# A change to a kernel

A Trainium2 kernel in raw Bass. Each change is traced through the code before it is run; then its result is given, and at the end why.

## The inputs

From the reference program:

~~~python
D_MODEL = 1024
BATCH = 1
SEQ = 1024
DEPTH = 1
DEC_BATCH = 8
DEC_SEQ = 4
PAST_LEN = 2048
PAGE_SIZE = 128
DH = 64
NSA_H = 8
NSA_KVH = 2
NSA_R = NSA_H // NSA_KVH
CMP_L = 32
CMP_S = 16
CMP_HID = 128
SEL_L = 64
SEL_N = 16
WIN = 512
SSD_H = 8
SSD_P = 64
SSD_INNER = SSD_H * SSD_P
SSD_G = 2
SSD_N = 64
SSD_CONV = 4
SSD_CONV_DIM = SSD_INNER + 2 * SSD_G * SSD_N
SSD_CHUNK = 128
DIL_PAIRS = ((128, 1), (512, 4), (2048, 16))
DIL_HG = 4
DIL_H = DIL_HG * len(DIL_PAIRS)
MEM_LEN = 256
MEM_H = 4
MEM_DH = 64
D_FF = 2816
FFN_CONV = 3
Q_BLOCK = 128
EPS = 1e-6
NEG = -1.0e30
FORCE_BONUS = 1.0e4
IN_SIZES = (NSA_H * DH, 6 * NSA_KVH * DH, 3 * NSA_H, SSD_INNER, SSD_CONV_DIM, SSD_H, 3 * DIL_H * DH, 3 * D_MODEL)
IN_COLS = sum(IN_SIZES)
kernel_name = 'hybrid_nsa_ssd_dilated_decoder_step'
~~~

The reference program's inputs, by name, type and shape:

~~~text
x_prompt: float32 [1, 1024, 1024]
x_sample: float32 [8, 4, 1024]
cache_nsa_kv: float32 [1, 160, 128, 4, 2, 64]
cache_nsa_win: float32 [1, 8, 512, 2, 2, 64]
state_ssm: float32 [1, 8, 8, 64, 64]
state_ssd_conv: float32 [1, 8, 3, 768]
cache_dil_w128: float32 [1, 8, 128, 2, 4, 64]
cache_dil_w512: float32 [1, 8, 512, 2, 4, 64]
cache_dil_w2048: float32 [1, 8, 2048, 2, 4, 64]
cache_mem_kv: float32 [1, 8, 256, 2, 4, 64]
state_ffn_conv: float32 [1, 8, 2, 5632]
page_table: int32 [8, 16]
mem_prompt: float32 [1, 256, 1024]
norm_g: float32 [1, 6, 1024]
w_in: float32 [1, 1024, 7968]
nsa_pe: float32 [1, 2, 32, 64]
nsa_cmp_w1: float32 [1, 2, 2048, 128]
nsa_cmp_w2: float32 [1, 2, 128, 64]
ssd_conv_w: float32 [1, 4, 768]
ssd_conv_b: float32 [1, 768]
ssd_dt_bias: float32 [1, 8]
ssd_a_log: float32 [1, 8]
ssd_d: float32 [1, 8]
ssd_norm_g: float32 [1, 512]
w_br_a: float32 [1, 512, 1024]
w_br_b: float32 [1, 512, 1024]
w_br_c: float32 [1, 256, 1024]
w_out: float32 [1, 1024, 1024]
mem_norm_g: float32 [1, 1024]
w_mq: float32 [1, 1024, 256]
w_mkv: float32 [1, 1024, 512]
w_mo: float32 [1, 256, 1024]
ffn_w_up: float32 [1, 1024, 5632]
ffn_conv_w: float32 [1, 3, 5632]
ffn_conv_b: float32 [1, 5632]
ffn_w_down: float32 [1, 2816, 1024]
~~~

## The kernel

This version passes the check below. Parts that the changes do not touch are left out, as marked.

~~~python
from contextlib import ExitStack
import numpy as np
import concourse.bass as bass
from concourse import mybir
F32 = mybir.dt.float32
I32 = mybir.dt.int32
ALU = mybir.AluOpType
ACT = mybir.ActivationFunctionType
AX = mybir.AxisListType
P = 128
D = 1024
DK = D // P
SEQ = 1024
PT = SEQ // P
DB, DT = 8, 4
NS = DB * DT
TOK = SEQ + NS
TILES = [(t * P, P) for t in range(PT)] + [(SEQ, NS)]
PAST = 2048
# ... lines 20 to 22 left out
NSA_H, KVH, NSA_R = 8, 2, 4
CMP_L, CMP_S, HID = 32, 16, 128
SEL_L, SEL_N = 64, 16
WIN = 512
SH, SP, SG, SN = 8, 64, 2, 64
# ... lines 28 to 31 left out
DG = 4
DILH = DG * len(DIL)
MEM = 256
DFF = 2816
FFK = DFF // P
# ... lines 37 to 70 left out
    def sb(self, name, shape, dt=F32):
        return self.stack.enter_context(self.nc.sbuf_tensor(f"{self.name}_{name}", shape, dt))
    def ps(self, name, shape):
        return self.stack.enter_context(self.nc.psum_tensor(f"{self.name}_{name}", shape, F32))
    def sem(self, name):
        self.sems.append(self.nc.alloc_semaphore(f"{self.name}_{name}"))
        return self.sems[-1]
def stand(eng, aside):
    eng.sem_inc(aside, 1)
# ... lines 80 to 84 left out
        self.pe, self.act, self.dve, self.pool, self.sp = pe, act, dve, pool, sp
# ... lines 86 to 114 left out
class Dense:
    RING = 4
    def __init__(self, nc, st, u_T, ins, proj, graw, parts):
        self.u_T, self.proj, self.graw, self.parts = u_T, proj, graw, parts
# ... lines 119 to 121 left out
        self.ps = [st.ps(f"ps{i}", [P, 512]) for i in range(2)]
        self.w_in = [st.sem("w0_in"), st.sem("w1_in")]
        self.product = st.sem("product")
# ... lines 125 to 165 left out
    def lane(self, n_units, on_act=(0,)):
        lo, hi = self.taken, self.taken + n_units
# ... lines 168 to 231 left out
        ps = [st.ps(f"ps{i}", [P, 4, P]) for i in range(4)]
# ... lines 233 to 297 left out
def cache_moves(ins, proj, outs):
# ... lines 299 to 323 left out
    kept = []
    kept.append((outs["dil2048_prompt"][0, 0, 0:PAST - SEQ].rearrange("(p a) s h d -> p (a s h d)", p=P), ins["k_pad"]))
    for name, w in (("nsa_win", WIN),) + tuple((f"dil{w}", w) for w, _ in DIL):
# ... lines 327 to 329 left out
        row = s.shape[1] // w
# ... lines 331 to 340 left out
def attention_lane(nc, st, rounds, n_tables, scale_table, ident, transfers, outs=2):
# ... lines 342 to 350 left out
    after = {first_task[i] - 1: i for i in range(1, len(rounds))}
# ... lines 352 to 372 left out
    S = [st.ps(f"S{i}", [P, 512]) for i in range(2)]
    T = [st.ps(f"T{i}", [P, 4, P]) for i in range(2)]
    O = [st.ps(f"O{i}", [P, 512]) for i in range(outs)]
# ... lines 376 to 538 left out
def nsa_prompt_lane(nc, st, ins, proj, kc_T, vc, oa_T, ident):
# ... lines 540 to 561 left out
    S = [st.ps(f"S{g}", [P, 512]) for g in range(KVH)]
    T = [st.ps(f"T{i}", [P, 4, P]) for i in range(2)]
    O = [st.ps(f"O{i}", [P, P]) for i in range(2)]
# ... lines 565 to 575 left out
    def units(i):
# ... lines 577 to 583 left out
        out, width = [], 512
        for part in sel + win + [("cmp", 0, n_cmp(i), TX + 8 * (PT - 1 - i), CX, 4)]:
            m = part[2] - part[1]
            if width + m > 512:
                out.append([])
                width = 0
# ... lines 590 to 595 left out
    def blocks(i):
# ... lines 597 to 599 left out
        both = sel + win
# ... lines 601 to 615 left out
    def pe_program(pe):
# ... lines 617 to 641 left out
        def values(s, j):
            group, last = group0[s] + j, n_groups(s) - 1
# ... lines 644 to 718 left out
    def dve_program(dve):
# ... lines 720 to 744 left out
        def weight(s):
            r, i = steps[s]
            dve.wait_ge(exped, 6 * (s + 1))
            gate = eg[:, i, :].rearrange("p (g x) -> p g x", g=KVH)[:, :, 3 * r:3 * r + 3]
# ... lines 749 to 835 left out
def dil_prompt_lane(nc, st, ins, proj, o_dil, ident):
# ... lines 837 to 847 left out
    def folded(ap, d):
        if d == 1:
            return [(slice(0, P), slice(0, PT), ap.rearrange("(t p) c -> p t c", p=P))]
        per = SEQ // d
# ... lines 852 to 861 left out
    def ready(n):
# ... lines 863 to 884 left out
        rounds.append(dict(preps=preps, tasks=tasks, ready=ready(n)))
# ... lines 886 to 895 left out
        for raw, which in ((k_raw[:, s], 1), (q_raw[:, s], 0), (v[:, s, 1:PT + 1], 2)):
# ... lines 897 to 902 left out
        for ps, ts, rows in folded(o_dil[g, 0:SEQ, pair], d):
# ... lines 904 to 922 left out
    return attention_lane(nc, st, rounds, DILH, scale_table, ident, transfers, outs=1)
def compress_lane(nc, st, ins, proj, kc_T, vc, ident):
# ... lines 925 to 929 left out
    packed = st.sb("packed", [P, 2, 2 * KVH, CMP_S * DH])
# ... lines 931 to 936 left out
    gate = st.sb("gate", [P, 2, KVH, P])
# ... lines 938 to 940 left out
    T = [st.ps(f"T{i}", [P, 4, P]) for i in range(2)]
    H = [st.ps(f"H{i}", [P, KVH, P]) for i in range(2)]
    O = [st.ps(f"O{i}", [P, P]) for i in range(2)]
# ... lines 944 to 946 left out
    hidden, gated, acted = st.sem("hidden"), st.sem("gated"), st.sem("acted")
# ... lines 948 to 985 left out
    def pool_program(pool):
        def pack(n):
            m, slot = size(n)[0], n % 2
            pool.wait_ge(rows_in[slot], landed(n))
            if n >= 2:
                pool.wait_ge(turned, 8 * (n - 1))
            pool.tensor_copy(packed[0:m, slot].rearrange("p h (l d) -> p l h d", d=DH),
                             rows[0:m, slot].rearrange("p l (h d) -> p l h d", d=DH)).then_inc(packs, 1)
# ... lines 994 to 1108 left out
def ssd(nc, ins, outs, proj, y_b, ident, beside):
    NH2 = SH // SG
    CH = PT
    IDX = dict(dA=0, nac=8, eac=16, dt=24, wend=32, dec=40)
    NSM = 44
    with Stage(nc, "ssd") as st:
# ... lines 1115 to 1148 left out
        state = st.sb("state", [P, NH2 * SP])
# ... lines 1150 to 1154 left out
        R = [st.ps(f"R{i}", [P, NH2, P]) for i in range(2)]
# ... lines 1156 to 1161 left out
        def col(name, c=None):
            lo = IDX[name]
# ... lines 1164 to 1293 left out
        def cs(m, slot, name):
            lo = IDX[name]
            return cur[0:m, slot, lo:lo + (NH2 if name == "dec" else SH)]
        def convolve(eng, n, slot, m, c0, c1, sem):
            x = x4[0:m, slot, :, c0:c1]
            eng.wait_ge(x_in[slot], x_count(n, slot))
            eng.tensor_tensor(x, x, cw[0:m, :, c0:c1], ALU.mult).then_inc(sem, 1)
            eng.wait_ge(sem, n * 4 + 1)
            eng.tensor_tensor(x[:, 0:4:2], x[:, 0:4:2], x[:, 1:4:2], ALU.add).then_inc(sem, 1)
            eng.wait_ge(sem, n * 4 + 2)
            eng.tensor_tensor(x[:, 0], x[:, 0], x[:, 2], ALU.add).then_inc(sem, 1)
            eng.wait_ge(sem, n * 4 + 3)
            eng.tensor_tensor(x[:, 0], x[:, 0], cb[0:m, c0:c1], ALU.add).then_inc(sem, 1)
# ... lines 1307 to 1599 left out
        last = Lane(DB + 2, last_pe, last_act, last_dve, None, last_sp)
        together(nc, (setup, 0.03, 0.12), (front, 0.13, 0.7), (scan, 0.205, 0.7), (last, 0.91, 0.09), *beside)
def nsa_sample_lane(nc, st, ins, proj, kc_T, vc, o_cmp, o_sel, o_win, ident):
    NB, BS = 2, DB // 2
# ... lines 1604 to 1608 left out
    width = c_new + DT
# ... lines 1610 to 1630 left out
    T = [st.ps(f"T{i}", [P, 4, P]) for i in range(2)]
    S = [st.ps(f"S{i}", [P, 512]) for i in range(2)]
    I = st.ps("I", [P, P])
    O = st.ps("O", [P, 3, P])
# ... lines 1635 to 1648 left out
    NSTEP = 3 + 4 + 1 + 2 * (SEL_N // 8) + 1 + 2 + 1
# ... lines 1650 to 1734 left out
    def copy(dve, g, pairs):
        dve.wait_ge(turned, g + 1)
        for out_, src in pairs:
            mm = dve.tensor_copy(out_, src)
        mm.then_inc(copied[g % 2], 1)
    def turned_into(g, k):
        bank = T[g % 2]
# ... lines 1742 to 1751 left out
    def act_program(act):
        def exp(b, br):
            lo, hi = branch[br]
# ... lines 1755 to 1779 left out
    def dve_program(dve):
# ... lines 1781 to 1784 left out
        for b in range(NB):
# ... lines 1786 to 1790 left out
            at = [b * NSTEP]
# ... lines 1792 to 1799 left out
            def shift(br, done):
                lo, hi = branch[br]
# ... lines 1802 to 1930 left out
def dil_sample_lanes(nc, st, ins, proj, o_dil, ident):
    NG, HD, R = len(DIL), DG * DH, 3
# ... lines 1933 to 1953 left out
    bank = st.ps("T", [P, 4, P])
    T, O, Z = bank[:, 0:3, :], bank[:, 3, :], bank[0:NS, 0:2, :]
    once, small_in, small_read = st.sem("once"), [st.sem("small0_in"), st.sem("small1_in")], st.sem("small_read")
    k_in, v_in = [st.sem(f"k_in{i}") for i in range(R)], [st.sem(f"v_in{i}") for i in range(VR)]
    multiplied, reduced, own_done = st.sem("multiplied"), st.sem("reduced"), st.sem("own_done")
# ... lines 1959 to 1962 left out
    B = 6
# ... lines 1964 to 2049 left out
    def pe_program(pe):
        for g in range(NG):
            n = segs(g)
            for s in range(STEPS):
# ... lines 2054 to 2058 left out
                elif s == 4:
                    pe.wait_ge(spread, g + 1)
                    pe.transpose(T[:, 1, :], sc[:, 0:P], ident[:, :])
                    pe.transpose(T[0:NS, 2, :], own_m[:, :, :].rearrange("r b t -> r (b t)"), ident[:, :]).then_inc(p_turned, 1)
                elif B <= s < B + DB:
                    b = s - B
# ... lines 2065 to 2082 left out
                elif s == B + DB + 1:
# ... lines 2084 to 2088 left out
    def act_program(act):
        for g in range(NG):
            for s in range(STEPS):
# ... lines 2092 to 2095 left out
                elif s == B + DB:
# ... lines 2097 to 2099 left out
                    for h in range(2):
                        r = slice(h * DH, (h + 1) * DH)
                        mm = act.copy(o_T[r, :, :], O[r, :].rearrange("d (a s h) -> d a s h", a=2, h=2)[:, :, :, h])
                    mm.then_inc(gathered, 1)
                elif s == B + DB + 2:
# ... lines 2105 to 2107 left out
                    act.copy(out[:, :, :], Z[:, :, :]).then_inc(rows_made, 1)
                yield
    def dve_program(dve):
        at = [0]
        def link(i):
            at[0] += 1
            i.then_inc(steps, 1)
            dve.wait_ge(steps, at[0])
        for g in range(NG):
            x = g % 2
            for s in range(STEPS):
# ... lines 2119 to 2125 left out
                elif s == 1:
                    dve.wait_ge(s_turned, g + 1)
                    i = dve.tensor_tensor(sc[:, 0:P], T[:, 0, :], tab[:, x, 0:P], ALU.add)
# ... lines 2129 to 2141 left out
                elif s == 5:
                    dve.wait_ge(p_turned, g + 1)
                    dve.tensor_copy(p_T[:, :], T[:, 1, :])
                    dve.tensor_copy(own_T[:, :], T[0:NS, 2, :]).then_inc(p_copied, 1)
                yield
    return Lane(NG * DB + 1, None, None, keys_dve, keys_pool, keys_sp), Lane(NG * STEPS, pe_program, act_program, dve_program, None, values_sp)
def combine_branches(nc, proj, o_cmp, o_sel, o_win, oa_T, o_dil, y_b, ident, o_T):
    n = len(TILES)
    NG = len(DIL)
    with Stage(nc, "comb") as st:
# ... lines 2152 to 2159 left out
        ps = [st.ps(f"ps{i}", [P, 4, P]) for i in range(6)]
# ... lines 2161 to 2168 left out
        with nc.Block() as block:
            @block.sync
            def _(sp):
                sp.wait_ge(cleared, 1)
                sp.dma_start(gates[:, :], proj[SEQ:TOK, C_GATE:C_Z]).then_inc(small_in, 16)
                for g in range(NG):
                    for pair in range(2):
                        src = o_dil[g, :, pair, 2 * DH:DCOL]
                        sp.dma_start(stats[:, 0:PT, g, pair, :], src[0:SEQ].rearrange(rows_p, p=P)).then_inc(small_in, 16)
                        sp.dma_start(stats[0:NS, PT, g, pair, :], src[SEQ:TOK]).then_inc(small_in, 16)
# ... lines 2179 to 2187 left out
                for i, o in enumerate((o_cmp, o_sel, o_win)):
                    sp.dma_start(a_in[:, i, :], o[SEQ:TOK, :]).then_inc(a_rows_in, 16)
                sp.wait_ge(a_T_in, 16 * NSA_R)
            @block.scalar
            def _(act):
                act.wait_ge(small_in, 16 * (1 + 4 * NG))
                act.activation(gates[:, :], gates[:, :], ACT.Sigmoid).then_inc(small, 1)
# ... lines 2195 to 2198 left out
                for t, (r0, m) in enumerate(TILES):
                    for j in (1, 2):
                        u, k = 2 * t + j - 1, min(4, OK - 4 * j)
                        act.wait_ge(turned, u + 1)
                        act.copy(o_T[:, 4 * j:4 * j + k, r0:r0 + m], ps[u % 6][:, 0:k, 0:m]).then_inc(copied, 1)
                act.wait_ge(turned, 2 * n + 1)
                act.copy(o_T[:, 0:4, SEQ:TOK], ps[2 * n % 6][:, 0:4, 0:NS]).then_inc(copied, 1)
            @block.vector
            def _(dve):
                dve.wait_ge(small, 2)
                dve.tensor_tensor(lse[:, :, :, :].rearrange("p t g (a h) -> p (t g a) h", a=2),
                                  lse[:, :, :, :].rearrange("p t g (a h) -> p (t g a) h", a=2),
                                  stats[:, :, :, :, 0:2].rearrange("p t g a h -> p (t g a) h"), ALU.subtract).then_inc(small, 1)
# ... lines 2212 to 2215 left out
                dve.tensor_tensor(over_g, over_g, top[:, :, :].unsqueeze(3).broadcast_to([P, n, DG, NG]),
                                  ALU.subtract).then_inc(small, 1)
# ... lines 2218 to 2269 left out
def merge_branches(nc, ins, graw, o_T, mix_T):
    third, ring = TOK // 3, 6
    with Stage(nc, "mix") as st:
        wb = st.sb("wb", [P, 2, OK, P])
        gate = st.sb("gate", [P, 2, 3, TOK])
        part = st.sb("part", [P, 2, 2, third])
        B = [st.ps(f"B{i}", [P, 512]) for i in range(ring)]
        w_in = [st.sem("w_in0"), st.sem("w_in1")]
        g_in = [st.sem("g_in0"), st.sem("g_in1")]
        gated, branch_made, weighted, merged = st.sem("gated"), st.sem("branch_made"), st.sem("weighted"), st.sem("merged")
# ... lines 2280 to 2282 left out
        with nc.Block() as block:
            @block.sync
            def _(sp):
                for m in range(DK):
# ... lines 2287 to 2289 left out
                    for b, (lo, hi) in enumerate(ranges):
                        if b == 0:
                            for g in range(KVH):
                                sp.dma_start(wb[g * DH:(g + 1) * DH, s, lo:hi, :], w_a[g, :, :, m * P:(m + 1) * P]).then_inc(w_in[s], 16)
                        else:
                            sp.dma_start(wb[:, s, lo:hi, :], branches[b][:, :, m * P:(m + 1) * P]).then_inc(w_in[s], 16)
                        sp.dma_start(gate[:, s, b, :], graw[b, m * P:(m + 1) * P, :]).then_inc(g_in[s], 16)
            @block.tensor
            def _(pe):
                for m in range(DK):
                    s = m % 2
                    pe.wait_ge(w_in[s], 64 * (m // 2 + 1))
                    for c in range(3):
                        for b, (lo, hi) in enumerate(ranges):
# ... lines 2304 to 2306 left out
                            for k in range(lo, hi):
                                mm = pe.matmul(B[u % ring][:, 0:third], wb[:, s, k, :], o_T[:, k, c * third:(c + 1) * third],
                                               start=(k == lo), stop=(k == hi - 1))
                            mm.then_inc(branch_made, 1)
            @block.scalar
            def _(act):
                for m in range(DK):
                    s = m % 2
                    act.wait_ge(g_in[s], 48 * (m // 2 + 1))
                    for b in range(3):
                        act.activation(gate[:, s, b, :], gate[:, s, b, :], ACT.Sigmoid).then_inc(gated, 1)
            @block.vector
            def _(dve):
                for m in range(DK):
                    s = m % 2
                    dve.wait_ge(gated, 3 * (m + 1))
                    for c in range(3):
                        cols = slice(c * third, (c + 1) * third)
                        out, n = mix_T[:, m, cols], 3 * m + c
                        for b in range(3):
# ... lines 2327 to 2330 left out
                            dve.tensor_tensor(out if b == 0 else part[:, n % 2, b - 1, :], gate[:, s, b, cols],
                                              B[u % ring][:, 0:third], ALU.mult).then_inc(weighted, 1)
# ... lines 2333 to 2337 left out
def project_out(nc, name, lhs_T, blocks, weight, gain_row, x_rows, out_rows):
    ring = 4
    with Stage(nc, name) as st:
# ... lines 2341 to 2345 left out
        ps = [st.ps(f"ps{i}", [P, D]) for i in range(ring)]
# ... lines 2347 to 2349 left out
        w_in_sem = [st.sem(f"w_in{i}") for i in range(parts)]
        product, squared, meaned, rooted = st.sem("product"), st.sem("squared"), st.sem("meaned"), st.sem("rooted")
        scaled, added = st.sem("scaled"), st.sem("added")
# ... lines 2353 to 2355 left out
        def store(sp, t):
            sp.wait_ge(added, t + 1)
            sp.dma_start(out_rows(t), y[0:TILES[t][1], t % 2, :]).then_inc(stored[t % 2], 16)
        with nc.Block() as block:
            @block.sync
            def _(sp):
                for i in range(parts):
                    sp.dma_start(w[:, cuts[i]:cuts[i + 1], :], w_k[:, cuts[i]:cuts[i + 1], :]).then_inc(w_in_sem[i], 16)
                sp.dma_start(gain[:, :], gain_row.partition_broadcast(P)).then_inc(gain_in, 16)
                for t, (r0, m) in enumerate(TILES):
                    if t >= 2:
                        sp.wait_ge(added, t - 1)
# ... lines 2368 to 2374 left out
            def _(pe):
                for t, (r0, m) in enumerate(TILES):
                    if t >= ring:
                        pe.wait_ge(scaled, 2 * (t - ring + 1))
                    for i in range(parts):
                        if t == 0:
                            pe.wait_ge(w_in_sem[i], 16)
# ... lines 2382 to 2385 left out
                    mm.then_inc(product, 1)
            @block.scalar
            def _(act):
                for t, (r0, m) in enumerate(TILES):
                    act.wait_ge(product, t + 1)
# ... lines 2391 to 2394 left out
                    act.wait_ge(meaned, t + 1)
                    act.activation(ss[0:m, 2, t % ring:t % ring + 1], ss[0:m, 1, t % ring:t % ring + 1],
                                   ACT.Sqrt).then_inc(rooted, 1)
            @block.vector
            def _(dve):
                dve.wait_ge(gain_in, 16)
                for t, (r0, m) in enumerate(TILES):
                    s = slice(t % ring, t % ring + 1)
                    dve.wait_ge(squared, t + 1)
                    dve.tensor_scalar(ss[0:m, 1, s], ss[0:m, 0, s], 1.0 / D, EPS, ALU.mult, ALU.add).then_inc(meaned, 1)
                    dve.wait_ge(rooted, t + 1)
                    dve.reciprocal(ss[0:m, 3, s], ss[0:m, 2, s]).then_inc(scaled, 1)
                    dve.wait_ge(scaled, 2 * t + 1)
                    dve.scalar_tensor_tensor(y[0:m, t % 2, :], ps[t % ring][0:m, :], ss[0:m, 3, s], gain[0:m, :],
                                             ALU.mult, ALU.mult).then_inc(scaled, 1)
            @block.gpsimd
            def _(pool):
                for t, (r0, m) in enumerate(TILES):
                    pool.wait_ge(scaled, 2 * t + 2)
# ... lines 2414 to 2420 stand in the diff
    s0 = pad + SEQ
    width = s0 + DB * seg
# ... lines 2423 to 2469 stand in the diff
                sp.dma_start(outs["ffn_conv_sample"][0].rearrange("b r n -> (b r) n"), last_rows[pad:tail, :]).then_inc(stored, 16)
# ... lines 2471 to 2498 stand in the diff
                    for i in range(4):
                        a, n = divmod(4 * g + i, NB)
                        mm = pe.transpose(ps[g % 4][0:tail, i * P:(i + 1) * P], last[:, a, n, :], ident[:, :])
# ... lines 2502 to 2580 stand in the diff
        w = st.sb("w", [P, DK, cols])
        rows = st.sb("rows", [P, 2, cols])
        ps = [st.ps(f"ps{i}", [P, cols]) for i in range(2)]
        w_in, product, copied, stored = (st.sem(x) for x in ("w_in", "product", "copied", "stored"))
        dst = outs["mem_kv_prompt"][0, 0].rearrange("m s h d -> m (s h d)")
        with nc.Block() as block:
            @block.sync
            def _(sp):
                sp.dma_start(w[:, :, :], ins["w_mkv"][0].rearrange("(k p) n -> p k n", p=P)).then_inc(w_in, 16)
                for t in range(2):
                    sp.wait_ge(copied, t + 1)
                    sp.dma_start(dst[t * P:(t + 1) * P], rows[:, t, :]).then_inc(stored, 16)
                sp.wait_ge(stored, 32)
            @block.tensor
            def _(pe):
                pe.wait_ge(w_in, 16)
                for t in range(2):
                    for k in range(DK):
                        mm = pe.matmul(ps[t][:, :], m_T[:, k, t * P:(t + 1) * P], w[:, k, :], start=(k == 0), stop=(k == DK - 1))
                    mm.then_inc(product, 1)
            @block.vector
            def _(dve):
                for t in range(2):
                    dve.wait_ge(product, t + 1)
                    dve.tensor_copy(rows[:, t, :], ps[t][:, :]).then_inc(copied, 1)
def tail(nc, ins, g_T, u_T, mem_kv, x_rows, x2, gain_cols, gain_rows, ident):
    HD, MT, RING = DG * DH, MEM // P, 5
    ORDER = [PT] + list(range(PT))
    SCALE = DH ** -0.5
    mix_T, w_out, SLOT = g_T[:, 0:DK, :], g_T[:, DK:2 * DK, 0:D], 2 * DK
    with Stage(nc, "tail") as st:
# ... lines 2612 to 2641 left out
        S = [st.ps(f"S{i}", [P, 512]) for i in range(2)]
        T_b = st.ps("T_b", [P, 4, P])
        T_c = st.ps("T_c", [P, 4, P])
        w_in, gain_in, g_in = [st.sem(f"w_in{i}") for i in range(4)], st.sem("gain_in"), st.sem("g_in")
        mq_in, mo_in, kv_in, kvs_in = st.sem("mq_in"), st.sem("mo_in"), st.sem("kv_in"), [st.sem(f"kvs_in{i}") for i in range(4)]
        x_in, stored = [st.sem(f"x_in{i}") for i in range(RING + 1)], [st.sem(f"stored{i}") for i in range(RING + 1)]
# ... lines 2648 to 2660 left out
        def slot(t):
            return g_T[0:TILES[t][1], SLOT + (t % RING if t < PT else RING), 0:D]
        def place(t):
            return (t % RING, t // RING + 1) if t < PT else (RING, 1)
# ... lines 2665 to 2679 left out
        def first_sp(sp):
# ... lines 2681 to 2683 left out
            for i in range(4):
                sp.dma_start(w_out[:, 2 * i:2 * i + 2, :], w_k[:, 2 * i:2 * i + 2, :]).then_inc(w_in[i], 16)
# ... lines 2686 to 2697 left out
            for t in range(2, RING):
# ... lines 2699 to 2723 left out
        def a_pe(pe):
            for i, t in enumerate(ORDER):
                r0, m = TILES[t]
                for q in range(4):
                    if i == 0:
                        pe.wait_ge(w_in[q], 16)
# ... lines 2730 to 2740 left out
        def a_act(act):
            for i, t in enumerate(ORDER):
# ... lines 2743 to 2752 left out
        def a_dve(dve):
            dve.wait_ge(gain_in, 32)
            for i, t in enumerate(ORDER):
# ... lines 2756 to 2765 left out
        def b_pool(pool):
            yield
            for i, t in enumerate(ORDER):
# ... lines 2769 to 2774 left out
        def b_act(act):
            for i, t in enumerate(ORDER):
# ... lines 2777 to 2788 left out
                if t == PT:
                    act.copy(q_s[:, :, :], T_b[:, 0:2, 0:m]).then_inc(copied_b, 1)
                else:
                    if t >= 2:
                        act.wait_ge(scored, t - 1)
                    act.copy(q_T[:, t % 2], T_b[:, 0:2, :]).then_inc(copied_b, 1)
                yield
                yield
        def b_dve(dve):
            for i, t in enumerate(ORDER):
# ... lines 2799 to 2817 left out
        def b_pe(pe):
            pe.wait_ge(g_copied, 1)
            for i, t in enumerate(ORDER):
# ... lines 2821 to 2851 left out
        def s_pe(pe):
            def score(n, j):
# ... lines 2854 to 2858 left out
                for blk in range(2):
                    mm = pe.matmul(S[0][32 * j:32 * (j + 1), 0:MEM], qz[:, blk, b, :], ks_T[:, j % 2, blk, :],
# ... lines 2861 to 2892 left out
        def s_dve(dve):
            for n in range(2):
# ... lines 2895 to 2910 left out
                dve.tensor_reduce(stat_s[:, 0:1], S[0][:, 0:MEM], AX.X, ALU.max).then_inc(steps_s, 1)
# ... lines 2912 to 2924 left out
        def s_act(act):
            for n in range(2):
                for j in range(4):
                    if j % 2 == 1:
# ... lines 2929 to 2931 left out
                        act.copy(ks_T[:, 1].rearrange("d b (t k) -> d (b t) k", k=P), T_c[:, :, :]).then_inc(copied_c, 1)
# ... lines 2933 to 3145 left out
def decoder_step(nc, ins, outs):
# ... lines 3147 to 3156 left out
    ident = const.sb("ident", [P, P])
# ... lines 3158 to 3178 left out
    moves, kept = cache_moves(ins, proj, outs)
# ... lines 3180 to 3186 left out
    with Stage(nc, "mixer") as part:
        u_T = part.sb("u_T", [P, DK, TOK])
# ... lines 3189 to 3210 left out
    with Stage(nc, "feed") as part:
        g_T = part.sb("g_T", [P, FFK, TOK])
# ... lines 3213 to 3216 left out
        with Stage(nc, "up") as inner:
            u_T = inner.sb("u_T", [P, DK, TOK])
# ... lines 3219 to 3225 left out
def constants():
# ... lines 3227 to 3235 left out
    for w, d in DIL:
        per, reach = SEQ // d, w // d
        both = banded(p + P - np.arange(2 * P)[None], reach)
# ... lines 3239 to 3266 left out
    last = (PAST + t) // SEL_L
# ... lines 3268 to 3276 left out
    row = np.arange(P)
# ... lines 3278 to 3295 left out
def kernel(**inputs):
# ... lines 3297 to 3299 left out
    arrays, ins, outs = {}, {}, {}
# ... lines 3301 to 3303 left out
        ins[name] = nc.dram_tensor(name, a.shape, mybir.dt.from_np(a.dtype), kind="ExternalInput").ap()
    for name, shape in OUTS:
        outs[name] = nc.dram_tensor(f"out_{name}", shape, F32, kind="ExternalOutput").ap()
# ... lines 3307 to 3309 left out
~~~

## The check

Each version is built for the chip and then run in the instruction-level simulator with its race detector on. The run must end, and the outputs must be finite and agree with the reference within bounds. A version can fail by a data race, a semaphore race, a deadlock, NaN or inf, wrong values, a read of memory that it has not written, or a refusal by the build. The simulator fills memory that was never written with NaN and refuses most reads of bytes that still belong to an earlier tile. The race detector takes semaphore waits and drains, with what follows from them, as order. Queue order serves between TensorE's matmuls and transposes, except in the row-tile case below; on another engine it does not order a compute instruction's write after an earlier compute instruction's read, whatever the distance. It also counts as data races, when nothing orders them, two engines on one PSUM bank and 32-partition quadrant, reads included; two matmuls from different row tiles of one tiling mode into one bank and quadrant; and two Pool instructions in which different Q7 cores both read or both write the same 16 partitions, the cores being counted from each operand's start partition. A wait on an engine's compute instruction covers its earlier compute instructions. Most reads of SBUF or PSUM bytes last written under another tensor's name are refused, padding included.

## Change 1, to the kernel above

~~~diff
--- before.py
+++ after.py
@@ -2414,7 +2414,8 @@
                     pool.wait_ge(x_in[t % 2], 16 * (t // 2 + 1))
                     pool.tensor_tensor(y[0:m, t % 2, :], y[0:m, t % 2, :], xt[0:m, t % 2, :], ALU.add).then_inc(added, 1)
 def ffn_up(nc, ins, outs, u_T, g_T, ident):
-    chunk = TOK // 3
+    quarter, half = TOK // 4, TOK // 2
+    KH = DK // 2
     K = 3
     pad = K - 1
     seg = DT + pad
@@ -2423,47 +2424,76 @@
     conv = width - pad
     tail = pad + DB * pad
     NB = DFF // P
-    copies = (1, 2, 4, 5, 6, 8)
+    cut = SEQ - 3 * quarter
+    ORDER = [(p, x) for p in ("P1", "P2", "P6", "P7", "P5", "P3", "P4") for x in range(2)]
+    NP = len(ORDER)
+    ADDS = ("C11 0", "C11 1", "U 0", "U 1", "V 0", "V 1", "C22 0", "C22 1", "C22 s", "W 0", "W 1",
+            "C12 0", "C12 1", "C12 s", "C21 0", "C21 1")
+    NA = len(ADDS)
+    RING = 7
+    def after(p, x):
+        return NP + ORDER.index((p, x)) + 1
     with Stage(nc, "ffn") as st:
         w = st.sb("w", [P, 2, DK, 2, P])
+        S = st.sb("S", [P, 3, KH, P])
+        T = st.sb("T", [P, 3, KH, half])
         h = st.sb("h", [P, 2, 2, width])
         c = st.sb("c", [P, 2, width])
-        sig = st.sb("sig", [P, width])
-        tap_raw = st.sb("tap_raw", [2 * NB, K + 1, P])
+        kept = st.sb("kept", [P, 2, 2, quarter])
         taps = st.sb("taps", [P, K + 1, 2 * NB])
         now = st.sb("now", [P, K + 1, 2])
         state = st.sb("state", [DB * pad, 2, 2, P])
         last = st.sb("last", [P, 2, NB, tail])
-        last_rows = st.sb("last_rows", [tail, 2 * NB * P])
-        ps = [st.ps(f"ps{i}", [P, 512]) for i in range(6)]
+        ps = [st.ps(f"ps{i}", [P, 512]) for i in range(RING)]
         st_ps = st.ps("st_ps", [P, 2, DB * pad])
         tap_in, tap_turned, ready = st.sem("tap_in"), st.sem("tap_turned"), st.sem("ready")
-        w_in_sem = [st.sem("w_in0"), st.sem("w_in1")]
-        product, st_turned = st.sem("product"), st.sem("state_turned")
-        h_copied, st_copied = st.sem("h_copied"), st.sem("state_copied")
+        w_in = [st.sem("w_in0"), st.sem("w_in1")]
+        product, st_turned, st_copied = st.sem("product"), st.sem("state_turned"), st.sem("state_copied")
+        T_made, S_made = st.sem("T_made"), st.sem("S_made")
+        held, summed = st.sem("held"), st.sem("summed")
         now_copied, convolved, gated = st.sem("now_copied"), st.sem("convolved"), st.sem("gated")
         silu, multiplied, aside = st.sem("silu"), st.sem("multiplied"), st.sem("aside")
-        last_packed, last_turned, last_copied = st.sem("last_packed"), st.sem("last_turned"), st.sem("last_copied")
+        packed, last_turned, last_copied = st.sem("packed"), st.sem("last_turned"), st.sem("last_copied")
         stored = st.sem("stored")
+        tap_raw = c[0:2 * NB, 0, 0:(K + 1) * P].rearrange("n (k p) -> n k p", p=P)
+        last_rows = u_T[0:tail].rearrange("p k t -> p (k t)")[:, 0:2 * NB * P]
         w_up = ins["ffn_w_up"][0].rearrange("(k p) (a n) -> p k a n", p=P, a=2)
         state_d = ins["state_ffn_conv"][0].rearrange("b r (a n) -> (b r) a n", a=2)
         def load(q, m, slot):
             for a in range(2):
-                q.dma_start(w[:, slot, :, a, :], w_up[:, :, a, bass.ds(m * P, P)]).then_inc(w_in_sem[slot], 16)
-            q.dma_start(state[:, slot], state_d[:, :, bass.ds(m * P, P)]).then_inc(w_in_sem[slot], 16)
+                q.dma_start(w[:, slot, :, a, :], w_up[:, :, a, bass.ds(m * P, P)]).then_inc(w_in[slot], 16)
+            q.dma_start(state[:, slot], state_d[:, :, bass.ds(m * P, P)]).then_inc(w_in[slot], 16)
+        def bank(p, x):
+            return ps[ORDER.index((p, x)) % RING]
+        def added(it, slot, name):
+            return n_of(it, slot, NA, NA + ADDS.index(name) + 1)
+        def A(slot, i, j):
+            return w[:, slot, KH * j:KH * (j + 1), i, :]
+        def B(i, j, x):
+            return u_T[:, KH * i:KH * (i + 1), half * j + quarter * x:half * j + quarter * (x + 1)]
+        def t_of(i, x):
+            return T[:, i, :, quarter * x:quarter * (x + 1)]
         def segments(row):
             return row[:, s0:width].rearrange("p (b r) -> p b r", r=seg)
+        def parts_of(n, a):
+            out = g_T[:, bass.ds(n, 1), :].rearrange("p o t -> p (o t)")
+            return ((out[:, 0:SEQ], c[:, a, 0:SEQ]),
+                    (out[:, SEQ:TOK].rearrange("p (b t) -> p b t", t=DT), segments(c[:, a, :])[:, :, 0:DT]))
+        def n_of(it, slot, per, add=0):
+            return it * (2 * per) + (per * slot + add)
         with nc.Block() as block:
             @block.sync
             def _(sp):
-                for k in range(K):
-                    sp.dma_start(tap_raw[:, k, :], ins["ffn_conv_w"][0, k].rearrange("(b p) -> b p", p=P)).then_inc(tap_in, 16)
-                sp.dma_start(tap_raw[:, K, :], ins["ffn_conv_b"][0].rearrange("(b p) -> b p", p=P)).then_inc(tap_in, 16)
                 for slot in range(2):
                     load(sp, slot, slot)
+                    if slot == 0:
+                        for k in range(K):
+                            sp.dma_start(tap_raw[:, k, :], ins["ffn_conv_w"][0, k].rearrange("(b p) -> b p", p=P)).then_inc(tap_in, 16)
+                        sp.dma_start(tap_raw[:, K, :], ins["ffn_conv_b"][0].rearrange("(b p) -> b p", p=P)).then_inc(tap_in, 16)
                 with sp.Fori(0, NB // 2 - 1) as it:
                     for slot in range(2):
-                        sp.wait_ge(product, it * 12 + 6 * (slot + 1))
+                        sp.wait_ge(product, n_of(it, slot, NP, 2 * NP))
+                        sp.wait_ge(st_turned, n_of(it, slot, 1, 1))
                         load(sp, it * 2 + 2 + slot, slot)
                 sp.wait_ge(last_copied, NB // 2)
                 sp.dma_start(outs["ffn_conv_prompt"][0, 0], last_rows[0:pad, :]).then_inc(stored, 16)
@@ -2471,28 +2501,47 @@
                 sp.wait_ge(stored, 32)
             @block.tensor
             def _(pe):
+                last_reader = dict(P2="C11", P6="U", P5="V", P7="W", P3="C12", P4="C21")
+                operands = dict(P1=(lambda slot: A(slot, 0, 0), lambda x: B(0, 0, x)), P2=(lambda slot: A(slot, 0, 1), lambda x: B(1, 0, x)),
+                                P6=(lambda slot: S[:, 0], lambda x: t_of(1, x)), P7=(lambda slot: S[:, 1], lambda x: B(0, 1, x)),
+                                P5=(lambda slot: A(slot, 1, 0), lambda x: t_of(0, x)), P3=(lambda slot: S[:, 2], lambda x: B(1, 1, x)),
+                                P4=(lambda slot: A(slot, 1, 1), lambda x: t_of(2, x)))
+                weights_made = dict(P6=3, P3=4)
+                inputs_made = dict(P6=(2, 4), P7=(5, 6), P4=(7, 8))
+                def block_products(it, slot):
+                    pe.wait_ge(w_in[slot], it * 48 + 48)
+                    for i, (p, x) in enumerate(ORDER):
+                        q, y = ORDER[(i + RING) % NP]
+                        if q == "P1":
+                            pe.wait_ge(held, n_of(it, slot, 2, 1 + y))
+                        else:
+                            name = f"{last_reader[q]} {'s' if q == 'P3' and y == 1 else y}"
+                            pe.wait_ge(summed, added(it, slot, name) - (NA if i < RING else 0))
+                        if p in weights_made:
+                            pe.wait_ge(S_made, n_of(it, slot, 4, weights_made[p]))
+                        if p in inputs_made:
+                            pe.wait_ge(T_made, inputs_made[p][x])
+                        lhs, rhs = operands[p]
+                        for k in range(KH):
+                            mm = pe.matmul(bank(p, x)[:, 0:quarter], lhs(slot)[:, k, :], rhs(x)[:, k, :],
+                                           start=(k == 0), stop=(k == KH - 1))
+                        mm.then_inc(product, 1)
+                    pe.wait_ge(st_copied, n_of(it, slot, 1, 1))
+                    stand(pe, aside)
+                    for a in range(2):
+                        mm = pe.transpose(st_ps[:, a, :], state[:, slot, a, :], ident[0:DB * pad, 0:DB * pad])
+                    mm.then_inc(st_turned, 1)
+                pe.sem_inc(product, NP)
                 pe.wait_ge(tap_in, 16 * (K + 1))
                 for k in range(K + 1):
-                    mm = pe.transpose(ps[0][:, k * 2 * NB:(k + 1) * 2 * NB], tap_raw[:, k, :], ident[0:2 * NB, 0:2 * NB])
+                    mm = pe.transpose(ps[2][:, k * 2 * NB:(k + 1) * 2 * NB], tap_raw[:, k, :], ident[0:2 * NB, 0:2 * NB])
                 mm.then_inc(tap_turned, 1)
                 pe.wait_ge(ready, 3)
                 with pe.Fori(0, NB // 2) as it:
                     for slot in range(2):
-                        pe.wait_ge(w_in_sem[slot], it * 48 + 48)
-                        pe.wait_ge(st_copied, it * 2 + (slot + 1))
-                        stand(pe, aside)
-                        for a in range(2):
-                            mm = pe.transpose(st_ps[:, a, :], state[:, slot, a, :], ident[0:DB * pad, 0:DB * pad])
-                        mm.then_inc(st_turned, 1)
-                        for u in range(6):
-                            a, x = divmod(u, 3)
-                            pe.wait_ge(h_copied, it * 16 + (8 * slot + copies[u]))
-                            for k in range(DK):
-                                mm = pe.matmul(ps[u][:, 0:chunk], w[:, slot, k, a, :], u_T[:, k, x * chunk:(x + 1) * chunk],
-                                               start=(k == 0), stop=(k == DK - 1))
-                            mm.then_inc(product, 1)
-                pe.wait_ge(last_packed, 4 + 2 * NB)
-                pe.wait_ge(h_copied, 8 + 8 * NB)
+                        block_products(it, slot)
+                pe.wait_ge(packed, 4 + 2 * NB)
+                pe.wait_ge(summed, NA + NA * NB)
                 for g in range(NB // 2):
                     if g >= 4:
                         pe.wait_ge(last_copied, g - 3)
@@ -2502,79 +2551,165 @@
                     mm.then_inc(last_turned, 1)
             @block.scalar
             def _(act):
-                act.sem_inc(h_copied, 8)
+                def hold(it, slot):
+                    act.wait_ge(summed, added(it, slot, "C12 s") - NA)
+                    for x in range(2):
+                        act.wait_ge(product, n_of(it, slot, NP, after("P1", x)))
+                        act.copy(kept[:, 0, x, :], bank("P1", x)[:, 0:quarter]).then_inc(held, 1)
+                def gate(it, slot):
+                    act.wait_ge(convolved, n_of(it, slot, 6, 12 + 3))
+                    for out, cs in parts_of(it * 2 + slot, 0):
+                        act.activation(out, cs, ACT.Sigmoid).then_inc(gated, 1)
                 act.wait_ge(ready, 3)
-                with act.Fori(0, NB // 2) as it:
-                    for slot in range(2):
-                        act.wait_ge(convolved, it * 12 + 6 * (slot + 1))
-                        act.wait_ge(last_packed, it * 4 + 2 * (slot + 1))
-                        for u in range(6):
-                            a, x = divmod(u, 3)
-                            lo, hi = x * chunk, min((x + 1) * chunk, SEQ)
-                            act.wait_ge(product, it * 12 + (6 * slot + u + 1))
-                            act.copy(h[:, slot, a, pad + lo:pad + hi], ps[u][:, 0:hi - lo]).then_inc(h_copied, 1)
-                            if hi - lo < chunk:
-                                act.copy(segments(h[:, slot, a, :])[:, :, pad:seg],
-                                         ps[u][:, hi - lo:chunk].rearrange("p (b t) -> p b t", t=DT)).then_inc(h_copied, 1)
-                        act.wait_ge(convolved, it * 12 + (6 * slot + 12 + 3))
-                        act.wait_ge(multiplied, it * 4 + 2 * (slot + 1))
-                        act.activation(sig[:, 0:conv], c[:, 0, 0:conv], ACT.Sigmoid).then_inc(gated, 1)
+                hold(0, 0)
+                with act.Fori(0, NB // 2 - 1) as it:
+                    hold(it, 1)
+                    gate(it, 0)
+                    hold(it + 1, 0)
+                    gate(it, 1)
+                hold(NB // 2 - 1, 1)
+                for slot in range(2):
+                    gate(NB // 2 - 1, slot)
                 for g in range(NB // 2):
                     act.wait_ge(last_turned, g + 1)
                     act.copy(last_rows[:, g * 4 * P:(g + 1) * 4 * P], ps[g % 4][0:tail, :]).then_inc(last_copied, 1)
             @block.vector
             def _(dve):
+                def add(out, a, b):
+                    dve.tensor_tensor(out, a, b, ALU.add).then_inc(summed, 1)
+                def states(it, slot):
+                    dve.wait_ge(packed, n_of(it, slot, 2, 2))
+                    dve.wait_ge(st_turned, n_of(it, slot, 1, 1))
+                    dve.tensor_copy(h[:, slot, :, s0:width].rearrange("p a (b r) -> p a b r", r=seg)[:, :, :, 0:pad],
+                                    st_ps[:, :, :].rearrange("p a (b r) -> p a b r", r=pad)).then_inc(st_copied, 1)
+                def made(it, slot, p, x):
+                    dve.wait_ge(product, n_of(it, slot, NP, after(p, x)))
+                def first_sums(it, slot):
+                    dve.wait_ge(packed, n_of(it, slot, 2, 2))
+                    for x in range(2):
+                        dve.wait_ge(held, n_of(it, slot, 2, 1 + x))
+                        made(it, slot, "P2", x)
+                        at = pad + quarter * x
+                        add(h[:, slot, 0, at:at + quarter], kept[:, 0, x, :], bank("P2", x)[:, 0:quarter])
+                    for x in range(2):
+                        made(it, slot, "P6", x)
+                        add(kept[:, 1, x, :], kept[:, 0, x, :], bank("P6", x)[:, 0:quarter])
+                def second_half(it, slot, a, p):
+                    row = h[:, slot, a, :]
+                    for x in range(2):
+                        made(it, slot, p, x)
+                        at, n = pad + half + quarter * x, quarter if x == 0 else cut
+                        add(row[:, at:at + n], kept[:, 0, x, 0:n], bank(p, x)[:, 0:n])
+                    add(segments(row)[:, :, pad:seg], kept[:, 0, 1, cut:quarter].rearrange("p (b t) -> p b t", t=DT),
+                        bank(p, 1)[:, cut:quarter].rearrange("p (b t) -> p b t", t=DT))
+                def second_sums(it, slot):
+                    for x in range(2):
+                        made(it, slot, "P5", x)
+                        dve.wait_ge(summed, added(it, slot, f"U {x}"))
+                        add(kept[:, 0, x, :], kept[:, 1, x, :], bank("P5", x)[:, 0:quarter])
+                    dve.wait_ge(summed, added(it, slot, "V 1"))
+                    second_half(it, slot, 1, "P7")
+                    for x in range(2):
+                        add(kept[:, 1, x, :], kept[:, 1, x, :], bank("P7", x)[:, 0:quarter])
+                    second_half(it, slot, 0, "P3")
+                    for x in range(2):
+                        made(it, slot, "P4", x)
+                        dve.wait_ge(summed, added(it, slot, f"W {x}"))
+                        at = pad + quarter * x
+                        add(h[:, slot, 1, at:at + quarter], kept[:, 1, x, :], bank("P4", x)[:, 0:quarter])
+                def convolve(it, slot, a):
+                    row, out = h[:, slot, a, :], c[:, a, 0:conv]
+                    base = 12 + 3 * a
+                    if a == 0:
+                        n = it * 2 + slot
+                        for i in range(2):
+                            dve.tensor_copy(now[:, :, i:i + 1], taps[:, :, bass.ds(n + i * NB, 1)]).then_inc(now_copied, 1)
+                        dve.wait_ge(st_copied, n_of(it, slot, 1, 2))
+                        dve.wait_ge(summed, added(it, slot, "C21 1"))
+                        dve.wait_ge(now_copied, n_of(it, slot, 2, 2))
+                        dve.wait_ge(multiplied, n_of(it, slot, 2, 2))
+                    dve.tensor_scalar(out, row[:, 0:conv], now[:, 0, a:a + 1], now[:, K, a:a + 1],
+                                      ALU.mult, ALU.add).then_inc(convolved, 1)
+                    for k in range(1, K):
+                        dve.wait_ge(convolved, n_of(it, slot, 6, base + k))
+                        dve.scalar_tensor_tensor(out, row[:, k:k + conv], now[:, k, a:a + 1], out,
+                                                 ALU.mult, ALU.add).then_inc(convolved, 1)
+                def gate(it, slot):
+                    dve.wait_ge(convolved, n_of(it, slot, 6, 18))
+                    for i, (out, cs) in enumerate(parts_of(it * 2 + slot, 0)):
+                        dve.wait_ge(gated, n_of(it, slot, 2, 1 + i))
+                        dve.tensor_tensor(out, out, cs, ALU.mult).then_inc(silu, 1)
+                def both(now_at, before):
+                    convolve(*before, 0)
+                    first_sums(*now_at)
+                    convolve(*before, 1)
+                    gate(*before)
+                    second_sums(*now_at)
+                    states(*now_at)
                 dve.sem_inc(st_copied, 1)
                 dve.sem_inc(convolved, 12)
+                dve.sem_inc(summed, NA)
                 dve.wait_ge(tap_turned, 1)
-                dve.tensor_copy(taps[:, :, :].rearrange("p k n -> p (k n)"), ps[0][:, 0:(K + 1) * 2 * NB]).then_inc(ready, 1)
+                dve.tensor_copy(taps[:, :, :].rearrange("p k n -> p (k n)"), ps[2][:, 0:(K + 1) * 2 * NB]).then_inc(ready, 1)
+                for x in range(2):
+                    dve.tensor_tensor(t_of(0, x), B(0, 1, x), B(0, 0, x), ALU.subtract).then_inc(T_made, 1)
+                    dve.wait_ge(T_made, 2 * x + 1)
+                    dve.tensor_tensor(t_of(1, x), B(1, 1, x), t_of(0, x), ALU.subtract).then_inc(T_made, 1)
+                for x in range(2):
+                    dve.tensor_tensor(B(0, 1, x), B(1, 1, x), B(0, 1, x), ALU.subtract).then_inc(T_made, 1)
+                dve.wait_ge(T_made, 4)
+                for x in range(2):
+                    dve.tensor_tensor(t_of(2, x), B(1, 0, x), t_of(1, x), ALU.subtract).then_inc(T_made, 1)
                 dve.wait_ge(ready, 3)
-                with dve.Fori(0, NB // 2) as it:
-                    for slot in range(2):
-                        n = it * 2 + slot
-                        for a in range(2):
-                            dve.tensor_copy(now[:, :, a:a + 1], taps[:, :, bass.ds(n + a * NB, 1)]).then_inc(now_copied, 1)
-                        dve.wait_ge(st_turned, it * 2 + (slot + 1))
-                        dve.wait_ge(last_packed, it * 4 + 2 * (slot + 1))
-                        dve.tensor_copy(h[:, slot, :, s0:width].rearrange("p a (b r) -> p a b r", r=seg)[:, :, :, 0:pad],
-                                        st_ps[:, :, :].rearrange("p a (b r) -> p a b r", r=pad)).then_inc(st_copied, 1)
-                        dve.wait_ge(st_copied, it * 2 + (slot + 2))
-                        dve.wait_ge(now_copied, it * 4 + 2 * (slot + 1))
-                        dve.wait_ge(multiplied, it * 4 + 2 * (slot + 1))
-                        for a in range(2):
-                            row, out = h[:, slot, a, :], c[:, a, 0:conv]
-                            base = 6 * slot + 12 + 3 * a
-                            dve.wait_ge(h_copied, it * 16 + (8 * slot + 8 + 4 * (a + 1)))
-                            dve.tensor_scalar(out, row[:, 0:conv], now[:, 0, a:a + 1], now[:, K, a:a + 1],
-                                              ALU.mult, ALU.add).then_inc(convolved, 1)
-                            for k in range(1, K):
-                                dve.wait_ge(convolved, it * 12 + (base + k))
-                                dve.scalar_tensor_tensor(out, row[:, k:k + conv], now[:, k, a:a + 1], out,
-                                                         ALU.mult, ALU.add).then_inc(convolved, 1)
-                        dve.wait_ge(gated, it * 2 + (slot + 1))
-                        dve.wait_ge(convolved, it * 12 + (6 * slot + 12 + 6))
-                        dve.tensor_tensor(sig[:, 0:conv], sig[:, 0:conv], c[:, 0, 0:conv], ALU.mult).then_inc(silu, 1)
+                first_sums(0, 0)
+                second_sums(0, 0)
+                states(0, 0)
+                with dve.Fori(0, NB // 2 - 1) as it:
+                    both((it, 1), (it, 0))
+                    both((it + 1, 0), (it, 1))
+                both((NB // 2 - 1, 1), (NB // 2 - 1, 0))
+                for a in range(2):
+                    convolve(NB // 2 - 1, 1, a)
+                gate(NB // 2 - 1, 1)
             @block.gpsimd
             def _(pool):
-                pool.sem_inc(last_packed, 4)
+                def weights(it, slot):
+                    pool.wait_ge(w_in[slot], it * 48 + 48)
+                    pool.wait_ge(product, n_of(it, slot, NP, after("P3", 1) - NP))
+                    n = n_of(it, slot, 4)
+                    pool.tensor_tensor(S[:, 1], A(slot, 0, 0), A(slot, 1, 0), ALU.subtract).then_inc(S_made, 1)
+                    pool.tensor_tensor(A(slot, 1, 0), A(slot, 1, 0), A(slot, 1, 1), ALU.add).then_inc(S_made, 1)
+                    pool.wait_ge(S_made, n + 2)
+                    pool.tensor_tensor(S[:, 0], A(slot, 1, 0), A(slot, 0, 0), ALU.subtract).then_inc(S_made, 1)
+                    pool.wait_ge(S_made, n + 3)
+                    pool.tensor_tensor(S[:, 2], A(slot, 0, 1), S[:, 0], ALU.subtract).then_inc(S_made, 1)
+                def pack(it, slot):
+                    pool.wait_ge(summed, added(it, slot, "C21 1"))
+                    out = last[:, :, bass.ds(it * 2 + slot, 1), :].rearrange("p a o r -> p a (o r)")
+                    pool.tensor_copy(out[:, :, 0:pad], h[:, slot, :, SEQ:SEQ + pad]).then_inc(packed, 1)
+                    pool.tensor_copy(out[:, :, pad:tail].rearrange("p a (b r) -> p a b r", r=pad),
+                                     h[:, slot, :, s0:width].rearrange("p a (b r) -> p a b r", r=seg)[:, :, :, DT:seg]).then_inc(packed, 1)
+                def gate(it, slot):
+                    for i, (out, cs) in enumerate(parts_of(it * 2 + slot, 1)):
+                        pool.wait_ge(silu, n_of(it, slot, 2, 1 + i))
+                        pool.tensor_tensor(out, out, cs, ALU.mult).then_inc(multiplied, 1)
+                pool.sem_inc(packed, 4)
                 pool.sem_inc(multiplied, 2)
                 for slot in range(2):
                     pool.memset(h[:, slot, :, 0:pad], 0.0).then_inc(ready, 1)
-                with pool.Fori(0, NB // 2) as it:
-                    for slot in range(2):
-                        n = it * 2 + slot
-                        pool.wait_ge(h_copied, it * 16 + (8 * slot + 16))
-                        stand(pool, aside)
-                        out = last[:, :, bass.ds(n, 1), :].rearrange("p a o r -> p a (o r)")
-                        pool.tensor_copy(out[:, :, 0:pad], h[:, slot, :, SEQ:SEQ + pad]).then_inc(last_packed, 1)
-                        pool.tensor_copy(out[:, :, pad:tail].rearrange("p a (b r) -> p a b r", r=pad),
-                                         h[:, slot, :, s0:width].rearrange("p a (b r) -> p a b r", r=seg)[:, :, :, DT:seg]).then_inc(last_packed, 1)
-                        pool.wait_ge(silu, it * 2 + (slot + 1))
-                        stand(pool, aside)
-                        out = g_T[:, bass.ds(n, 1), :].rearrange("p o t -> p (o t)")
-                        pool.tensor_tensor(out[:, 0:SEQ], sig[:, 0:SEQ], c[:, 1, 0:SEQ], ALU.mult).then_inc(multiplied, 1)
-                        pool.tensor_tensor(out[:, SEQ:TOK].rearrange("p (b t) -> p b t", t=DT), segments(sig)[:, :, 0:DT],
-                                           segments(c[:, 1, :])[:, :, 0:DT], ALU.mult).then_inc(multiplied, 1)
+                weights(0, 0)
+                with pool.Fori(0, NB // 2 - 1) as it:
+                    stand(pool, aside)
+                    weights(it, 1)
+                    pack(it, 0)
+                    gate(it, 0)
+                    weights(it + 1, 0)
+                    pack(it, 1)
+                    gate(it, 1)
+                weights(NB // 2 - 1, 1)
+                for slot in range(2):
+                    pack(NB // 2 - 1, slot)
+                    gate(NB // 2 - 1, slot)
 def memory_kv(nc, ins, outs, m_T):
     cols = 2 * DG * DH
     with Stage(nc, "mkv") as st:
~~~

### Trace

1. Hunks in order.
 - Header of `ffn_up`: `quarter`=264, `half`=528, `KH`=4, `cut`=232. `ORDER` has 14 products and `ADDS` has 16 sums. `RING`=7.
 - Allocations: new `S`, `T`, `kept`. `sig` is gone. `tap_raw` becomes a view of `c` and `last_rows` a view of `u_T`. PSUM is 7 banks plus `st_ps`. New semaphores are `T_made`, `S_made`, `held`, `summed` and `packed`.
 - SP: slot 0 weights load before the taps; reload waits are on `product` and `st_turned`.
 - PE: a seven-product Winograd scheme per block, with state transposes after the products.
 - Act: `hold` copies P1 and `gate` writes the sigmoid into `g_T`.
 - DVE: builds T, makes the sums, convolves and does the first gate multiply.
 - Pool: `weights` builds S and overwrites `A(slot, 1, 0)`; then `pack` and `gate`.

2. Is the algebra right? S[1]=A11-A21, A(1,0) becomes S1=A21+A22, S[0]=S1-A11, S[2]=A12-S[0]. T0=B12-B11, T1=B22-T0, B(0,1) becomes B22-B12, T2=B21-T1 (sign reversed).
 - C11=P1+P2, U=P1+P6, V=U+P5, C22=V+P7, W=U+P7, C12=V+P3, C21=W+P4. The reversed T2 turns the usual minus into this plus.
 - Second half, x=1: 792+232=1024, and the remaining 32 columns go to the segments. The values are right.

3. Are PSUM banks reused safely? Product i uses bank i%7.
 - i=0 waits for "W 1" of the previous block, i=1 "V 0", i=3 "C12 0", i=4 "C12 s", i=6 "C21 1". i=7 and 8 wait on `held`, i=9 "C11 0", i=11 "U 0", i=13 "W 0".
 - Each is the last reader of the bank's former product, since the DVE emits sums in `ADDS` order. For block 0, i=0 needs 16+11-16=11, met by `dve.sem_inc(summed, NA)`. Bank reuse closes there.

4. Is `kept` overwritten too early?
 - Act's `hold` waits for "C12 s" minus NA: 14 for block 0, 30 for block 1. That is the last reader of `kept[:, 0]`.
 - U rewrites `kept[:, 1]` after `convolve(*before, 0)` has waited for "C21 1".
 - V rewrites `kept[:, 0]` after the wait on `U {x}`, which covers C11 and U. W comes after `dve.wait_ge(summed, added(it, slot, "V 1"))`. C21 waits for `W {x}`. All are ordered.

5. The DVE's T section: does `B(0, 1, x)` get written before its reads by T0 end? The x=0 pass waits for `T_made` 1 and the x=1 pass for 3 (`2 * x + 1`), so both T0 instructions are complete before the in-place writes 5 and 6. T2 runs after `dve.wait_ge(T_made, 4)`. PE waits (2,4), (5,6), (7,8) match these increments.

6. Pool's `weights`, block 0, n=0:
 - `pool.tensor_tensor(S[:, 1], A(slot, 0, 0), A(slot, 1, 0), ALU.subtract)` reads `w[:, 0, 0:4, 1, :]` and increments `S_made` to 1.
 - The very next line is `pool.tensor_tensor(A(slot, 1, 0), A(slot, 1, 0), A(slot, 1, 1), ALU.add)`, which writes the same `w[:, 0, 0:4, 1, :]`.
 - `pool.wait_ge(S_made, n + 2)` stands only after both. Is anything between them? No wait and no drain is. The earlier waits on `w_in` and `product` precede both instructions.
 - Does queue order serve? The check grants it between TensorE instructions only; on another engine a write is not ordered after an earlier read. The shared partitions belong to the same Q7 cores, but that answers the stale-byte hazard between cores, not the detector's rule for a write after a read. The Trainium skill's GPSIMD page says completion gates only what waits on the instruction's semaphore.
 - The middle block, n=4·10=40, and the last, n=84, have the same pair: the first wait inside is for n+2. This is an unordered write after a read on every trip.

7. The rest of `weights`: S[0] reads the new A(1,0) after n+2. S[2] reads S[0] after n+3. PE waits n+3 for P6 and n+4 for P3. Former S contents were last read by P3 1 of the previous block, and `after("P3", 1) - NP` waits for it (12 for block 0, under the initial 14).

8. Reload: for block n, SP waits for `product` 14n+28 and `st_turned` n+1. PE passed `S_made` 4n+4, so Pool has finished with the slot too. Each load adds 48, which matches `it * 48 + 48`.

9. `h`, `c`, `now`:
 - `first_sums` waits for `packed` 2n+2; the initial 4 serves n=0 and 1, and n=2 needs `pack` of block 0. Convolution readers of that slot ended at `dve.wait_ge(convolved, n_of(it, slot, 6, 18))`.
 - `c` is rewritten after `multiplied` 2n+2, which follows silu and the sigmoid. `now` is protected by the same wait for 18.
 - The states wait is n+2 with initial 1, so block 0's copy gives 2.

10. Can it deadlock? DVE in `both(1, 0)` needs `held` of block 1, and Act runs `hold(it, 1)` before `gate(it, 0)`. `first_sums` of block 2 needs S of block 2, and Pool runs `weights(it + 1, 0)` before `pack(it, 1)` and `gate(it, 1)`. `weights` of block 2 needs P3 1 of block 1, which asks for U 0 of block 1. The final trips follow the same order, so no cycle appears.

11. Aliases. `tap_raw` in `c` is read by PE, and DVE writes `c` after `tap_turned`. `last_rows` in `u_T` is written by Act after `last_turned`, behind all matmuls and, through `summed`, behind the DVE's reads. Both views keep their tensor's own name.

12. Space per partition: g_T 92928, u_T 33792, w 16384, S 6144, T 25344, h 17184, c 8592, kept 4224, taps 704, now 32, state 2048, last 3168, in all 210544. With `ident` 512 it is 211056, against about 208 KiB. Other live tensors may be in left-out lines, so the total cannot be called complete. The printed ones fit. PSUM is exactly 8 banks.

13. Weighing. The printed tensors fit, sums and banks are ordered, and no cycle is seen. The certain fault is step 6: Pool overwrites `A(slot, 1, 0)` with no wait after the instruction that reads it, from the first block. The values would probably come out right, but the race detector should report a data race there. Unseen space use is the lesser risk.

Verdict before the run: it fails with a data race (chance of passing: 10 in 100).

### Result

The version passed the check. It also gave the right result on a Trainium2 chip.

## Why change 1 passed

A near version failed with a data race:

~~~text
RaceCondition: Single-core race (core 0)
WRITE(ffn_state) without proper synchronization with prior op READ(ffn_state) which is PE instruction #6551, but this WRITE is only synchronized with PE instructions through #6550. The current op is SDMA packets on HWDGE queue of SP (qSPDynamicHW) engines 0,1,2,3,4,5,6,7,8,9,10,11,12,13,14,15 (#1378 on engine 0).
Prior Instruction I-24698 :  PE Matmult out=[dt.float32@ffn_st_ps_set:[[32, 128], [1, 16]]] in=[dt.float32@const_ident_set:[[128, 16], [1, 16]], dt.float32@ffn_state_set:[[512, 16], [1, 128]]] start_tensor_calc=True stop_tensor_calc=True is_transpose=True tile_size=(32, 128) tile_position=(0, 0) 
[cut]
~~~

From that version to this one:

~~~diff
--- before.py
+++ after.py
@@ -2494,4 +2494,5 @@
                     for slot in range(2):
                         sp.wait_ge(product, n_of(it, slot, NP, 2 * NP))
+                        sp.wait_ge(st_turned, n_of(it, slot, 1, 1))
                         load(sp, it * 2 + 2 + slot, slot)
                 sp.wait_ge(last_copied, NB // 2)
~~~

The easiest place to break is SP's reload of `state` and `w`. In `block_products` the two state transposes come after all fourteen products. `sp.wait_ge(product, n_of(it, slot, NP, 2 * NP))` reaches only 14n+28, the last product of block n: 14 from `pe.sem_inc(product, NP)` plus 14(n+1). `sp.wait_ge(st_turned, n_of(it, slot, 1, 1))` asks for n+1, which the second transpose increments, so both reads are over before `load`.

The near version lacks only that line. Its message names the SP DMA's write of `ffn_state` against the read by PE #6551, a transpose into `ffn_st_ps`, with synchronization only through #6550. That #6550 is the last product matmul is likely.

The old code had the transposes before the products, so its `product` wait covered them.

The blamed Pool pair raised no message. The second instruction itself reads the bytes it overwrites. Likely the detector compares its write with the engine's latest reader of those bytes, which is that same instruction; no run shows this directly. For the chip, the Trainium skill's GPSIMD page says each core starts the next instruction once its share of the current one is finished. Both instructions use the same partitions on the same cores. The chip run gave the right result.

The trace in hindsight. Step 6 went wrong. It took `pool.tensor_tensor(A(slot, 1, 0), A(slot, 1, 0), A(slot, 1, 1), ALU.add)` as a bare write after the earlier read in `S[:, 1]`. The check's sentence that queue order does not order a write after an earlier read supports that reading, and the result disagrees with it for this pair. The step assumed without testing that an in-place update is treated like any other write. The printed operands show that output and first input are identical, with the same start partition as the preceding read. Step 6 also cited the GPSIMD page only for completion and semaphores, leaving out that a core goes on after finishing its own share.

Step 13 called this fault certain on the strength of step 6, which the pass refutes.

Step 8 gave both SP waits with the right numbers but never said that the transposes follow the products, so it did not show why `st_turned` is needed. The other counts, among them banks, `kept`, `S_made` and the 211056 bytes, hold on recount.

To carry over. When reads are moved behind the instruction whose semaphore guards a buffer's reload, check that the reload also waits for the moved readers. Before calling a same-engine Pool write after read a certain race, check whether the writer itself reads exactly those bytes on the same partitions.
